# Start-up loads, warm-up and first three weight units reworked; attention step schedule shifted

A Trainium2 kernel in raw Bass, reviewed for correctness before it was run.

## The reference

~~~python
import jax, jax.numpy as jnp
from jax import lax
import numpy as np
D_MODEL = 2048
BATCH = 1
SEQ = 256
DEPTH = 2
N_MIXERS = 2
EPS = 1e-6
CHUNK = 128
GMLP_WIDTH = D_MODEL
GMLP_GROUP = 128
GMLP_GROUPS = GMLP_WIDTH // GMLP_GROUP
HEAD_DIM = 128
HEADS_PER_GROUP = D_MODEL // 256
DILATION_CONFIGS = ((128, 1), (512, 4), (2048, 16))
N_DIL = len(DILATION_CONFIGS)
ATTN_WIDTH = HEADS_PER_GROUP * HEAD_DIM
QKV_WIDTH = 3 * N_DIL * ATTN_WIDTH
ROT_DIM = HEAD_DIM // 4
ROPE_THETA = 500000.0
FFN_DIM = 5632
CONV_WIDTH = 3
kernel_name = "hybrid_gmlp_dilated_attn_convffn"
def rms_norm(x, g):
    xf = x.astype(jnp.float32)
    y = xf * lax.rsqrt(jnp.mean(xf * xf, axis=-1, keepdims=True) + EPS)
    return (y * g.astype(jnp.float32)).astype(x.dtype)
def layer_norm(x, g, b):
    xf = x.astype(jnp.float32)
    mu = jnp.mean(xf, axis=-1, keepdims=True)
    xc = xf - mu
    var = jnp.mean(xc * xc, axis=-1, keepdims=True)
    y = xc * lax.rsqrt(var + EPS) * g.astype(jnp.float32) + b.astype(jnp.float32)
    return y.astype(x.dtype)
def rotary_tables(seq):
    pos = jnp.arange(seq, dtype=jnp.float32)
    inv = jnp.float32(ROPE_THETA) ** (-jnp.arange(0, ROT_DIM, 2, dtype=jnp.float32) / ROT_DIM)
    ang = pos[:, None] * inv[None, :]
    return jnp.cos(ang), jnp.sin(ang)
def apply_partial_rope(t, cos, sin):
    half = ROT_DIM // 2
    c = cos[None, :, None, None, :].astype(t.dtype)
    s = sin[None, :, None, None, :].astype(t.dtype)
    t1 = t[..., :half]
    t2 = t[..., half:ROT_DIM]
    return jnp.concatenate([t1 * c - t2 * s, t1 * s + t2 * c, t[..., ROT_DIM:]], axis=-1)
def gmlp_chunk_mixer(h, w_in, ln_g, ln_b, w_s, b_s, w_out):
    B, S, _ = h.shape
    z = jax.nn.gelu(h @ w_in)
    u, v = jnp.split(z, 2, axis=-1)
    v = layer_norm(v, ln_g, ln_b)
    vc = v.reshape(B, S // CHUNK, CHUNK, GMLP_GROUPS, GMLP_GROUP)
    causal = jnp.tril(jnp.ones((CHUNK, CHUNK), dtype=bool))
    ws = jnp.where(causal[None], w_s, 0).astype(v.dtype)
    mixed = jnp.einsum('gts,bnsgc->bntgc', ws, vc) + b_s.T[None, None, :, :, None].astype(v.dtype)
    return (u * mixed.reshape(B, S, GMLP_WIDTH)) @ w_out
def dilated_group_attention(q, k, v, window, dilation):
    B, S, H, E = q.shape
    d = dilation
    wb = window // dilation
    L = S // d
    nb = -(-L // wb)
    Lp = nb * wb
    pad_end = ((0, 0), (0, Lp - L), (0, 0), (0, 0), (0, 0))
    pad_front = ((0, 0), (wb, 0), (0, 0), (0, 0), (0, 0))
    def strided(t):
        return jnp.pad(t.reshape(B, L, d, H, E), pad_end)
    def context(t):
        tp = jnp.pad(t, pad_front).reshape(B, nb + 1, wb, d, H, E)
        return jnp.concatenate([tp[:, :-1], tp[:, 1:]], axis=2)
    qb = strided(q).reshape(B, nb, wb, d, H, E)
    kc = context(strided(k))
    vc = context(strided(v))
    s = jnp.einsum('bnqrhe,bnkrhe->bnrhqk', qb, kc).astype(jnp.float32) * (HEAD_DIM ** -0.5)
    qi = jnp.arange(wb)[:, None]
    kj = jnp.arange(2 * wb)[None, :]
    dist = wb + qi - kj
    band = (dist >= 0) & (dist <= wb)
    key_sub = jnp.arange(nb)[:, None] * wb - wb + jnp.arange(2 * wb)[None, :]
    mask = band[None] & (key_sub >= 0)[:, None, :]
    s = jnp.where(mask[None, :, None, None], s, -jnp.inf)
    m = jnp.max(s, axis=-1, keepdims=True)
    p = jnp.exp(s - m)
    den = jnp.sum(p, axis=-1, keepdims=True)
    lse = (m + jnp.log(den))[..., 0]
    o = jnp.einsum('bnrhqk,bnkrhe->bnqrhe', p / den, vc.astype(jnp.float32))
    o = o.reshape(B, Lp, d, H, E)[:, :L].reshape(B, S, H, E)
    lse = jnp.transpose(lse, (0, 1, 4, 2, 3)).reshape(B, Lp, d, H)[:, :L].reshape(B, S, H)
    return o, lse
def dilated_attention_mixer(h, w_qkv, w_o, cos, sin):
    B, S, _ = h.shape
    qkv = (h @ w_qkv).reshape(B, S, 3, N_DIL, HEADS_PER_GROUP, HEAD_DIM)
    q = apply_partial_rope(qkv[:, :, 0], cos, sin)
    k = apply_partial_rope(qkv[:, :, 1], cos, sin)
    v = qkv[:, :, 2]
    outs, lses = [], []
    for g, (window, dilation) in enumerate(DILATION_CONFIGS):
        o_g, l_g = dilated_group_attention(q[:, :, g], k[:, :, g], v[:, :, g], window, dilation)
        outs.append(o_g)
        lses.append(l_g)
    wts = jax.nn.softmax(jnp.stack(lses), axis=0)
    o = jnp.einsum('gbsh,gbshe->bshe', wts, jnp.stack(outs))
    return o.reshape(B, S, ATTN_WIDTH).astype(h.dtype) @ w_o
def conv_ffn(h, w_gate, w_up, conv_w, conv_b, w_down):
    g = h @ w_gate
    g = lax.conv_general_dilated(
        g, conv_w[:, None, :].astype(g.dtype), window_strides=(1,),
        padding=[(CONV_WIDTH - 1, 0)], dimension_numbers=('NWC', 'WIO', 'NWC'),
        feature_group_count=FFN_DIM) + conv_b.astype(g.dtype)
    return (jax.nn.silu(g) * (h @ w_up)) @ w_down
def setup_inputs(seed: int = 0) -> dict:
    key = jax.random.key(seed)
    ks = jax.random.split(key, 24)
    n_a = (DEPTH + 1) // 2
    n_b = DEPTH // 2
    f32 = jnp.float32
    def dense(k, shape, fan_in):
        return jax.random.normal(k, shape, f32) * (fan_in ** -0.5)
    def gain(k, shape):
        return 1.0 + 0.02 * jax.random.normal(k, shape, f32)
    return {
        "x": jax.random.normal(ks[0], (BATCH, SEQ, D_MODEL), f32),
        "a_ln": gain(ks[1], (n_a, D_MODEL)),
        "a_w_in": dense(ks[2], (n_a, D_MODEL, 2 * GMLP_WIDTH), D_MODEL),
        "a_sgu_ln_g": gain(ks[3], (n_a, GMLP_WIDTH)),
        "a_sgu_ln_b": 0.02 * jax.random.normal(ks[4], (n_a, GMLP_WIDTH), f32),
        "a_w_s": dense(ks[5], (n_a, GMLP_GROUPS, CHUNK, CHUNK), CHUNK),
        "a_b_s": gain(ks[6], (n_a, GMLP_GROUPS, CHUNK)),
        "a_w_out": dense(ks[7], (n_a, GMLP_WIDTH, D_MODEL), GMLP_WIDTH),
        "b_ln": gain(ks[8], (n_b, D_MODEL)),
        "b_w_qkv": dense(ks[9], (n_b, D_MODEL, QKV_WIDTH), D_MODEL),
        "b_w_o": dense(ks[10], (n_b, ATTN_WIDTH, D_MODEL), ATTN_WIDTH),
        "ffn_ln": gain(ks[11], (DEPTH, D_MODEL)),
        "ffn_w_gate": dense(ks[12], (DEPTH, D_MODEL, FFN_DIM), D_MODEL),
        "ffn_w_up": dense(ks[13], (DEPTH, D_MODEL, FFN_DIM), D_MODEL),
        "ffn_conv_w": dense(ks[14], (DEPTH, CONV_WIDTH, FFN_DIM), CONV_WIDTH),
        "ffn_conv_b": 0.02 * jax.random.normal(ks[15], (DEPTH, FFN_DIM), f32),
        "ffn_w_down": dense(ks[16], (DEPTH, FFN_DIM, D_MODEL), FFN_DIM),
        "final_ln": gain(ks[17], (D_MODEL,)),
    }
def reference(x, a_ln, a_w_in, a_sgu_ln_g, a_sgu_ln_b, a_w_s, a_b_s, a_w_out,
              b_ln, b_w_qkv, b_w_o, ffn_ln, ffn_w_gate, ffn_w_up, ffn_conv_w,
              ffn_conv_b, ffn_w_down, final_ln):
    cos, sin = rotary_tables(x.shape[1])
    h = x
    for i in range(DEPTH):
        j = i // N_MIXERS
        if i % N_MIXERS == 0:
            h = h + gmlp_chunk_mixer(rms_norm(h, a_ln[j]), a_w_in[j], a_sgu_ln_g[j],
                                     a_sgu_ln_b[j], a_w_s[j], a_b_s[j], a_w_out[j])
        else:
            h = h + dilated_attention_mixer(rms_norm(h, b_ln[j]), b_w_qkv[j], b_w_o[j], cos, sin)
        h = h + conv_ffn(rms_norm(h, ffn_ln[i]), ffn_w_gate[i], ffn_w_up[i],
                         ffn_conv_w[i], ffn_conv_b[i], ffn_w_down[i])
    return rms_norm(h, final_ln)
_drawn_inputs = setup_inputs
def setup_inputs(seed=0):
    import zlib
    import numpy as np
    out = dict(_drawn_inputs(seed))
    spreads = {}
    factors = {'a_ln': 3.035,
     'a_sgu_ln_g': 7.091,
     'a_sgu_ln_b': 6.998,
     'a_b_s': 4.583,
     'b_ln': 8.0,
     'ffn_ln': 3.277,
     'ffn_conv_b': 4.669,
     'final_ln': 2.82}
    for name, (base, spread) in spreads.items():
        noise = np.random.default_rng([zlib.crc32(name.encode()), seed]).standard_normal(out[name].shape)
        drawn = base * np.exp(spread * noise) if base else spread * noise
        out[name] = __import__('jax').numpy.asarray(drawn.astype(out[name].dtype))
    for name, factor in factors.items():
        out[name] = (out[name] * factor).astype(out[name].dtype)
    return out
~~~

## The kernel before

This version passed the check below.

Parts that the change does not touch are left out, as marked.

~~~python
from contextlib import ExitStack
import numpy as np
import concourse.bass as bass
from concourse import mybir
F32 = mybir.dt.float32
F32R = mybir.dt.float32r
BF16 = mybir.dt.bfloat16
U16 = mybir.dt.uint16
ACT = mybir.ActivationFunctionType
ALU = mybir.AluOpType
AX_X = mybir.AxisListType.X
P = 128
S = 256
D = 2048
KT = D // P
FFN = 5632
FB = FFN // P
HEADS = 8
GROUPS = 3
E = 128
CHUNK = 128
EPS = 1e-6
ROT = E // 4
HALF = ROT // 2
THETA = 500000.0
DILATIONS = ((128, 1), (512, 4), (2048, 16))
MASKED = -1e30
UT = 8
RING = 4
AHEAD = 2
UC = UT * P
U_V = 0
U_U = U_V + KT * KT // UT
U_AO = U_U + KT * KT // UT
U_F0 = U_AO + KT * KT // UT
U_D0 = U_F0 + 2 * FB * KT // UT
U_QKV = U_D0 + KT * FB // UT
V_TILES = 4
V_BLOCKS = HEADS * GROUPS // V_TILES
V_UNITS = V_TILES * KT // UT
V_FIRST = V_BLOCKS - 2
QK_BLOCKS = 2 * GROUPS * HEADS // V_TILES
U_HEADS = U_QKV + V_FIRST * V_UNITS
HEAD_STEPS = (QK_BLOCKS + 2) * V_UNITS
U_VLAST = U_HEADS + QK_BLOCKS * V_UNITS
U_WO = U_HEADS + HEAD_STEPS
U_F1 = U_WO + KT * HEADS // UT
U_D1 = U_F1 + 2 * FB * KT // UT
UNITS = U_D1 + KT * FB // UT
P_AO = 0
P_F0 = P_AO + KT // 2
P_D0 = P_F0
P_QKV = P_D0 + KT // 2
P_WO = P_QKV
P_F1 = P_WO + KT // 2
P_D1 = P_F1
X_LOADS = KT // 2
BESIDE = 2
ABREAST = 3
HALVED = 2
SQUARED_EARLY = {4: 0, 5: 1, 8: 2, 10: 3}
SQUARED_AT = {10: (4, 5), 11: (6, 7)}
COLS = 4 * P
BLOCKS = D // COLS
BLOCK_UNITS = KT * 4 // UT
V_ORDER = [(c, n) for n in range(BESIDE) for c in range(ABREAST)] + \
    [(c, n) for c in range(ABREAST) for n in range(BESIDE, BLOCK_UNITS)] + \
    [(c, n) for c in range(ABREAST, BLOCKS) for n in range(BLOCK_UNITS)]
V_DONE = [1 + max(u for u, (b, _) in enumerate(V_ORDER) if b == c) for c in range(BLOCKS)]
X_UNITS = [V_ORDER.index((0, n)) for n in range(BLOCK_UNITS)]
OPENING = X_UNITS[-1] + 1
SKEW = 32
LINE = 256
LAST_UNITS = FB * 4 // UT
ENDING = RING
MIX_AT = {12: 0, 16: 1, 21: 2, 28: 3}
WS_HIGH_AT = range(24, 28)
V_HIGH_AT = (10, 12, 14, 17)
V_LOW_AT = (11, 13, 15, 20)
U_GATE_AT = (17, 19, 25, 32)
U_CUT_AT = (18, 21, 26, 32)
U_SET_AT = (22, 25, 30, 36)
AO_SPLIT = ((0, range(6)), (1, range(4)), (0, range(6, 8)), (1, range(4, 8)), (2, range(8)), (3, range(8)))
AO_ORDER = [(c, n) for c, ns in AO_SPLIT for n in ns]
AO_DONE = [1 + max(u for u, (b, _) in enumerate(AO_ORDER) if b == c) for c in range(BLOCKS)]
R_U = 0
R_AO = R_U + BLOCKS
R_D0 = R_AO + BLOCKS
R_QK = R_D0 + BLOCKS
ROW_TURNS = 4 * 16
SET_AFTER = 4
H_CUT_AT = (9, 4, 4, 4)
H_TURN_AT = (11, 6, 6, 6)
H_SET_AT = (20, 18, 18, 18)
F_UNITS = 4 * KT // UT
F_BLOCKS = 2 * FB // 4
F_ORDER = [(0, n) for n in range(6)] + [(1, 0), (1, 1), (0, 6), (0, 7)] + [(1, n) for n in range(2, F_UNITS)]
F_MEAN_AT = 9
F_CUTS = 2 * F_BLOCKS
F_TURNS = 4 * 16
LEAD = F_UNITS + AHEAD + RING
FIRST_TURNS_AT = {4: (0, 0), 5: (0, 1), 6: (1, 0), 7: (1, 1)}
TURNS_AT = {2: (0, 0), 3: (0, 1), 5: (1, 0), 6: (1, 1)}
BY_DMA = HEADS - 2
SCORED_AT = [24 * (n // 2) + (23, 35)[n % 2] for n in range(HEADS - 1)] + [103]
ATTEND_AT = [SCORED_AT[n] + 14 for n in range(BY_DMA - 1)] + [106]
QR_AT = [24 * (n // 2) + (15, 23)[n % 2] for n in range(HEADS)]
VS_AT = [SCORED_AT[n] + 6 for n in range(BY_DMA)] + [106]
P_TURNS = 4 * 16
LOW_LATER = 3
C_BLN = 0
C_FLN = KT
C_CONV = 3 * KT
VECS = C_CONV + 2 * 4 * FB
GAINS = {1: C_FLN, 2: C_BLN, 3: C_FLN + KT}
NORM_PAIRS = KT // 2
def pair_of(j):
    return bass.ds(2 * j, 2)
def one(c):
# ... lines 120 to 124 left out
SC = 2 * Q0
def by_parity(ap):
    return ap.rearrange("p (i r) -> p r i", r=2)
def pieces(ap):
    return ap.rearrange("p (r q i) -> p r q i", r=2, q=2)
def woven(ap):
    return ap.rearrange("p (a b) -> p b a", a=2)
def parities(ap):
    return ap.rearrange("p (r i) -> p r i", r=2)
def trunk(nc, w_stream, x_t, gain_d, vecs_d, ln_row, ws_t, bs_t, mask_d, rope_d, fin_row, out):
    with ExitStack() as ctx:
        def sb(name, shape, dt=F32):
            return ctx.enter_context(nc.sbuf_tensor(name, shape, dt))
        def sem(name):
            return ctx.enter_context(nc.semaphore(name))
        row = 2 * S * 4
        sb("lead", [P, (-(-(-nc.sbuf_base // 64) * 64) % row) // 4])
        raw = [sb(f"raw{i}", [P, UC]) for i in range(RING)]
        w_hi = [sb(f"w_hi{i}", [P, UC + LINE // 4], F32R) for i in range(RING)]
        w_lo = [sb(f"w_lo{i}", [P, UC + LINE // 4], F32R) for i in range(RING)]
        h = sb("h", [P, KT, S])
        x_at = nc.sbuf_base + SKEW
        arena_at = x_at + KT * row
        arena_bytes = FB * row + LINE
        sb("moving", [P, (KT + FB) * 2 * S + (SKEW + LINE) // 4])
        X = nc.alloc_sbuf_tensor_at("X", [P, KT, 2 * S], F32R, offset=x_at)
        assert x_at % row == SKEW and arena_at % row == SKEW
        vecs = sb("vecs", [P, VECS])
        gain = sb("gain", [P, KT])
        tok_std = sb("tok_std", [P, 2])
        tok_rinv = sb("tok_rinv", [P, 2])
        v_rows = sb("v_rows", [P, 2, BLOCKS])
        v_sum = sb("v_sum", [P, 2])
        v_shift = sb("v_shift", [P, 2])
        v_squares = sb("v_squares", [P, 2, 2])
# ... lines 160 to 163 left out
        std = std_rinv[:, 0, :]
        sums_at = nc.sbuf_base
        sums = sb("sums", [P, 2, 2 * S])
        ssum = sums[:, 0, :]
# ... lines 168 to 182 left out
        rope = sb("rope", [P, 2, 4, HALF])
        def place(name, at, shape, dt=F32):
            assert at + int(np.prod(shape[1:])) * 4 <= arena_bytes
            return nc.alloc_sbuf_tensor_at(name, shape, dt, offset=arena_at + at)
        hid = place("hid", 0, [P, FB, 2 * S], F32R)
        BLK = S * 4
        V = place("V", 0, [P, 2, D])
        U = place("U", KT * BLK, [P, 2, D])
        GX = place("GX", 2 * KT * BLK, [P, KT, 2 * S], F32R)
        at = 4 * KT * BLK
        WS = place("WS", at, [P, KT, P])
        ws_lo = place("ws_lo", at, [P, KT, P], F32R)
        v_hi_part = [place(f"v_hi_part{i}", at + (16 + 4 * i) * BLK, [P, 2, COLS], F32R) for i in range(2)]
        row_feats = [place(f"row_feats{i}", at + (8 + 4 * i) * BLK, [P, 4, S]) for i in range(2)]
        V_lo = place("V_lo", 0, [P, 2, D], F32R)
        ws_hi_parts = [place(f"ws_hi_part{c}", (36, 38, 46)[c] * BLK, [P, 4, P], F32R) for c in range(BLOCKS - 1)]
        v_junk = place("v_junk", 2 * KT * BLK, [P, D // 2])
        ln_gain = place("ln_gain", 3 * KT * BLK, [P, D])
        ln_bias = place("ln_bias", 3 * KT * BLK + D * 4, [P, D])
        warm_r = place("warm_r", 2 * KT * BLK, [P, 2 * S], F32R)
        warm_b = place("warm_b", 2 * KT * BLK + 2 * BLK, [P, 2 * S], BF16)
        OX = place("OX", 0, [P, HEADS, 2 * S], F32R)
        at = HEADS * 2 * BLK
        QK = [place(f"QK{i}", at + i * 6 * BLK, [P, GROUPS, 2, S]) for i in range(2)]
        at += 12 * BLK
        VA = place("VA", at, [P, 2, HEADS * GROUPS * E])
        at += 2 * HEADS * GROUPS * E * 4
        qk_rows = place("qk_rows", at, [P, 2, COLS])
        at += 4 * BLK
        sm = place("sm", at, [P, SC])
        pt = [place(f"pt{i}", at + (1 + i) * SC * 4, [P, 2, S]) for i in range(2)]
        p_hi = [place(f"p_hi{i}", at + (1 + i) * SC * 4 + 2 * BLK, [P, 2, S], F32R) for i in range(2)]
        mask = place("mask", at + 3 * SC * 4, [P, SC])
        at += 4 * SC * 4
        down_feats = [nc.alloc_sbuf_tensor_at(f"down_feats{i}", [P, 4, S], F32, offset=x_at + (12 + 2 * i) * row)
# ... lines 218 to 222 left out
        QR = [place(f"QR{i}", at + i * 4 * BLK, [P, 2, 2 * S], F32R) for i in range(2)]
# ... lines 224 to 226 left out
        VS = [place(f"VS{i}", at + i * 2 * BLK, [P, 2, 2, E], F32R) for i in range(2)]
        Z = nc.alloc_sbuf_tensor_at("Z", [P, 2, D], F32, offset=x_at)
        y_junk = nc.alloc_sbuf_tensor_at("y_junk", [P, 2, COLS], F32, offset=x_at + 2 * D * 4)
        planes = nc.alloc_sbuf_tensor_at("planes", [P, 2, 4, S], U16, offset=x_at + 2 * D * 4 + 2 * COLS * 4)
        fin_gain = nc.alloc_sbuf_tensor_at("fin_gain", [P, D], F32, offset=x_at + 3 * D * 4)
        ws_hi_parts.append(nc.alloc_sbuf_tensor_at("ws_hi_part3", [P, 4, P], F32R, offset=sums_at + 2 * S * 4))
        acc = [ctx.enter_context(nc.psum_tensor(f"acc{i}", [P, 2, 2 * S], F32)) for i in range(2)]
        sc_ps = ctx.enter_context(nc.psum_tensor("sc_ps", [P, 3, 512], F32))
        sc_flat = sc_ps[:, :, :].rearrange("p b c -> p (b c)")
        misc = ctx.enter_context(nc.psum_tensor("misc", [P, 512], F32))
        v_acc = [acc[0], acc[1], sc_ps, acc[1]]
        mix_banks = [[sc_ps[:, 0, :], sc_ps[:, 1, :]], [sc_ps[:, 2, :], misc[:, :]]]
        out_ps = [sc_ps[:, 2, 0:S], misc[:, 0:S]]
        score_parts = ((0, Q0, 0), (Q0, SC, Q0))
        raw_landed = [sem(f"raw_landed{i}") for i in range(RING)]
        raw_half = [sem(f"raw_half{i}") for i in range(HALVED)]
        hi_half = sem("hi_half")
        lo_half = sem("lo_half")
        gain_landed = sem("gain_landed")
        vecs_landed = sem("vecs_landed")
        ln_landed = sem("ln_landed")
        x_landed = [sem(f"x_landed{i}") for i in range(X_LOADS)]
        ws_landed = sem("ws_landed")
        bs_landed = sem("bs_landed")
        mask_landed = sem("mask_landed")
# ... lines 252 to 255 left out
        units_done = sem("units_done")
        warm_set = sem("warm_set")
        cleared = sem("cleared")
        ident_set = sem("ident_set")
        ws_masked = sem("ws_masked")
# ... lines 261 to 392 left out
        def turned_of(t, g):
            return p_turns[:, t, P * (2 * g - 1):2 * P * g]
        def token_runs(tile):
            return tile[:, :, :].rearrange("p t (n q) -> p t n q", n=2)
        def sm_plane(r):
# ... lines 398 to 404 left out
        def vec(c):
            return vecs[:, c:c + 1]
        def placed(tiles, slot, u, a=0, b=UC):
            turned = u < U_WO or u >= U_F1
            at = SKEW // 4 if turned else 0
# ... lines 410 to 412 left out
        def pair_tiles(u):
            i = X_UNITS.index(u)
            return 2 * i, 2 * i + 1
        def first_v(h_):
            return VA[:, :, E * GROUPS * h_:E * (GROUPS * h_ + 1)]
        block = ctx.enter_context(nc.Block())
        @block.sync
        def _(sp):
            def load(u, q, slot):
                sp.dma_start(raw[slot][:, :], w_stream[u, :, :]).then_inc(raw_landed[slot], 16)
            def load_x(i):
                sp.dma_start(h[:, 2 * i:2 * i + 2, :], x_t[:, 2 * i:2 * i + 2, :]).then_inc(x_landed[i], 16)
            for u in range(RING):
                if u in X_UNITS:
                    load_x(X_UNITS.index(u))
                if u < HALVED:
                    sp.dma_start(raw[u][:, 0:UC // 2], w_stream[u, :, 0:UC // 2]).then_inc(raw_half[u], 16)
                    sp.dma_start(raw[u][:, UC // 2:UC], w_stream[u, :, UC // 2:UC]).then_inc(raw_landed[u], 16)
                else:
                    load(u, 0, u)
            for u in range(RING, OPENING):
                if u in X_UNITS:
                    load_x(X_UNITS.index(u))
                sp.wait_ge(lo_ready, u + 1 - RING)
                load(u, u // RING, u % RING)
            sp.dma_start(vecs[:, :], vecs_d).then_inc(vecs_landed, 16)
            def next_unit(u):
                sp.wait_ge(lo_ready, u + 1 - RING)
                load(u, None, u % RING)
            def loads(first, last):
                with sp.Fori(first // RING, last // RING) as q:
                    for slot in range(RING):
                        sp.wait_ge(lo_ready, RING * q + (slot + 1 - RING))
                        load(RING * q + slot, q, slot)
            def turn_planes(layer, b, p, r):
                sp.wait_ge(f_cut, F_CUTS * layer + 2 * b + r + 1)
                if b > 0:
                    sp.wait_ge(gu_set, 4 * b + (4 * F_BLOCKS * layer + 2 * p - 2))
                for t in range(2):
                    a = 2 * P * p
                    sp.dma_start(f_turned[p][r][:, :, P * t:P * (t + 1)],
                                 turned_planes[r][:, t, a:a + 2 * P].rearrange("p (g f) -> p g f", g=2),
                                 transpose=True).then_inc(f_landed[layer][p], 16)
            def turn_head(h_, r):
                sp.wait_ge(p_cut, 2 * h_ + r + 1)
                wait_pos(sp, p_set, 2 * h_)
                for t in range(2):
                    sp.dma_start(p_landing[r][:, t, :].rearrange("p (n q) -> p n q", n=4),
                                 p_planes[:, r, 2 * S * t:2 * S * (t + 1)].rearrange("p (n q) -> p n q", n=4),
                                 transpose=True).then_inc(p_landed[h_ % 2], 16)
            def turn_rows(n, r):
                sp.wait_ge(row_cut, 2 * n + r + 1)
                wait_pos(sp, row_set, 2 * n)
                for t in range(2):
                    sp.dma_start(row_planes[r][:, :, P * t:P * (t + 1)],
                                 turned_planes[r][:, t, :].rearrange("p (g f) -> p g f", g=4),
                                 transpose=True).then_inc(row_landed, 16)
            def loads_and_turns(at, turns):
                for n, u in turns:
# ... lines 472 to 515 left out
            def store(t, half):
                cols = slice(D // 2 * half, D // 2 * (half + 1))
                sp.dma_start(out[P * t:P * (t + 1), cols], Z[:, t, cols]).then_inc(out_written, 16)
            for t in range(2):
                for half in range(2):
                    sp.wait_ge(y_out_dve[t], half + 1)
                    sp.wait_ge(y_out_act[t], half + 1)
                    store(t, half)
            sp.wait_ge(out_written, 4 * 16)
        @block.gpsimd
        def _(pool):
            nc.gpsimd.memset(mean_w[:, :], 1.0 / D).then_inc(cleared, 1)
            nc.gpsimd.memset(eps[:, :], EPS).then_inc(cleared, 1)
            nc.gpsimd.memset(gu[:, :, 0:2], 0.0).then_inc(cleared, 1)
            nc.gpsimd.memset(ident[:, :], 0.0).then_inc(cleared, 1)
            pool.wait_ge(cleared, 4)
            nc.gpsimd.affine_select(out=ident[:, :], in_=ident[:, :], compare_op=ALU.not_equal, fill=1.0,
                                    base=0, pattern=[[-1, P]], channel_multiplier=1).then_inc(ident_set, 1)
            def norm_sums(n, pairs):
                pool.wait_ge(ms_ready, n)
                if n == 2:
                    pool.wait_ge(f_cut, F_CUTS)
                if n == 3:
                    pool.wait_ge(attended, BY_DMA)
                nc.gpsimd.memset(ssum[:, :], 0.0).then_inc(ss_clear, 1)
                pool.wait_ge(ss_clear, n + 1)
                with pool.Fori(0, pairs) as i:
                    pool.wait_ge(squared, pairs * (n - 1) + 1 + i)
                    pool.wait_ge(ss_added, pairs * n + i)
                    nc.gpsimd.tensor_tensor(ssum[:, :], ssum[:, :], sq[:, :, :].rearrange("p a b -> p (a b)"),
                                            ALU.add).then_inc(ss_added, 1)
                pool.wait_ge(ss_added, pairs * (n + 1))
                nc.gpsimd.tensor_tensor(ssum[:, 0:S], ssum[:, 0:S], ssum[:, S:2 * S], ALU.add).then_inc(ss_folded, 1)
            nc.gpsimd.memset(ssum[:, :], 0.0).then_inc(ss_clear, 1)
            pool.wait_ge(ss_clear, 1)
            pool.wait_ge(units_done, U_V + OPENING + 1)
            pool.dma_start(WS[:, :, :], ws_t).then_inc(ws_landed, 16)
            pool.wait_ge(units_done, U_V + OPENING + 5)
            pool.dma_start(ws_bias[:, :], bs_t).then_inc(bs_landed, 16)
            pool.wait_ge(units_done, U_V + 2 * BLOCK_UNITS + 3)
            pool.dma_start(ln_gain[:, :], ln_row[0:1, :].partition_broadcast(P)).then_inc(ln_landed, 16)
            pool.wait_ge(ws_landed, 16)
            nc.gpsimd.affine_select(out=WS[:, :, :], in_=WS[:, :, :], compare_op=ALU.is_ge, fill=0.0,
                                    base=0, pattern=[[0, KT], [1, P]], channel_multiplier=-1).then_inc(ws_masked, 1)
            pool.wait_ge(units_done, U_V + 3 * BLOCK_UNITS)
            pool.dma_start(ln_bias[:, :], ln_row[1:2, :].partition_broadcast(P)).then_inc(ln_landed, 16)
            for c in range(BLOCKS):
                pool.wait_ge(ws_high, c + 1)
                nc.gpsimd.tensor_tensor(ws_lo[:, 4 * c:4 * c + 4, :], WS[:, 4 * c:4 * c + 4, :], ws_hi_parts[c][:, :, :],
                                        ALU.subtract).then_inc(ws_low, 1)
            norm_sums(1, KT // 2)
            norm_sums(2, KT // 2)
            pool.wait_ge(units_done, U_QKV)
            pool.dma_start(rope[:, :, :], rope_d).then_inc(rope_landed, 16)
            pool.dma_start(mask[:, :], mask_d).then_inc(mask_landed, 16)
            pool.wait_ge(p_set, 2 * BY_DMA)
            nc.gpsimd.memset(gu[:, :, 0:2], 0.0).then_inc(cleared, 1)
            norm_sums(3, KT // 2)
            pool.wait_ge(units_done, U_D1)
            pool.dma_start(fin_gain[:, :], fin_row.partition_broadcast(P)).then_inc(fin_landed, 16)
        @block.scalar
        def _(act):
            def split_step(first, s, rounds=0):
# ... lines 579 to 581 left out
                wait_pos(act, units_done, RING * rounds + (c + 1 - RING))
                nc.scalar.activation(placed(w_hi, slot, exact(c, rounds)), raw[slot][:, :], ACT.Copy).then_inc(hi_ready, 1)
            def settled():
                act.wait_ge(vecs_landed, 16)
            def square_pair(n, pr):
                wait_pos(act, ss_added, NORM_PAIRS * n + pr)
                nc.scalar.activation(sq[:, :, :], h[:, pair_of(pr), :], ACT.Square).then_inc(squared, 1)
            def norm_high(n, pr):
                settled()
# ... lines 591 to 638 left out
            def h_turn(c, n):
# ... lines 640 to 644 left out
                act.dma_start(turned_planes[r][:, t, P * k:P * (k + 1)], planes[:, r, k, P * t:P * (t + 1)],
                              transpose=True).then_inc(h_turned[c], 16)
            def y_square(c, t):
                n = 2 * c + t
# ... lines 649 to 692 left out
                    if k == (2 if first else 0):
                        f_evac(layer, u0, b, i)
                    if not isinstance(i, int) or b > 0:
                        f_stage(layer, 4 * i + (2 * b - 2 + k // 4), k % 4)
            def token_root(n):
                act.wait_ge(ms_ready, n + 1)
                act.wait_ge(cleared, 4)
                nc.scalar.activation(tok_std[:, :], misc[:, S:S + 2], ACT.Sqrt, bias=eps[:, :]).then_inc(tok_rms, 1)
            def ffn(layer, u0, ud, pd):
                for s in range(4, F_UNITS):
                    split_step(u0, s)
                    if layer == 0:
                        block_norm(1, P_AO, BLOCKS - 1, s)
# ... lines 706 to 729 left out
                        h_turn(c, 2 * k)
                        h_turn(c, 2 * k + 1)
                nc.scalar.activation(std[:, 0:1], eps[:, :], ACT.Sqrt).then_inc(rms_ready, 1)
                for t in range(2):
                    y_square(BLOCKS - 1, t)
                    y_out(t)
            act.dma_start(gain[:, :], gain_d).then_inc(gain_landed, 16)
            act.wait_ge(cleared, 4)
            nc.scalar.activation(std[:, 0:1], eps[:, :], ACT.Copy).then_inc(rms_ready, 1)
            act.wait_ge(gain_landed, 16)
            def x_high(kt):
                act.wait_ge(x_landed[kt // 2], 16)
                nc.scalar.activation(X[:, kt, 0:S], h[:, kt, :], ACT.Copy, scale=gain[:, kt:kt + 1]).then_inc(x_hi, 1)
            def x_square(i):
                wait_pos(act, ss_added, i - 1)
                nc.scalar.activation((tsum, hc)[i % 2][:, :, :], h[:, pair_of(i), :], ACT.Square).then_inc(x_squared, 1)
            x_high(0)
            for u in range(HALVED):
                act.wait_ge(raw_half[u], 16)
                nc.scalar.activation(placed(w_hi, u, u, 0, UC // 2), raw[u][:, 0:UC // 2], ACT.Copy).then_inc(hi_half, 1)
                if u == 0:
                    x_high(1)
                act.wait_ge(raw_landed[u], 16)
                nc.scalar.activation(placed(w_hi, u, u, UC // 2, UC), raw[u][:, UC // 2:UC], ACT.Copy).then_inc(hi_ready, 1)
            for u in range(HALVED, OPENING):
                if u in X_UNITS:
                    for kt in pair_tiles(u):
                        x_high(kt)
# ... lines 758 to 760 left out
            for s in range(OPENING - AHEAD, BLOCKS * BLOCK_UNITS + 4):
                split_step(U_V, s)
                for i in SQUARED_AT.get(s, ()):
                    x_square(i)
                if s == BLOCK_UNITS + 5:
                    act.wait_ge(ms_ready, 1)
                    act.wait_ge(cleared, 4)
                    nc.scalar.activation(tok_std[:, :], misc[:, S:S + 2], ACT.Sqrt, bias=eps[:, :]).then_inc(tok_rms, 1)
                if s == BLOCK_UNITS + 6:
                    v_evac(0, 0)
                    v_evac(0, 1)
                for c in range(1, BLOCKS):
                    if s in (V_DONE[c], V_DONE[c] + 1):
# ... lines 774 to 778 left out
            for k in range(4, KT * KT // UT + 4):
                split_step(U_U, k)
                if k < 7:
                    v_square(k - 3)
                if k == 8:
                    act.wait_ge(v_var_ready, 1)
                    act.wait_ge(cleared, 4)
                    nc.scalar.activation(v_std[:, :], v_var[:, :], ACT.Sqrt, bias=eps[:, :], scale=1.0 / D)\
                        .then_inc(v_std_ready, 1)
                if k % BLOCK_UNITS == 0:
                    u_evac(k // BLOCK_UNITS - 1)
                for c in range(BLOCKS - 1):
                    if k == U_SET_AT[c] + 1:
# ... lines 792 to 891 left out
        def _(dve):
# ... lines 893 to 899 left out
            def x_low(n, pr):
                for b in range(2):
# ... lines 902 to 905 left out
                    nc.vector.scalar_tensor_tensor(to, source, vecs[:, one(GAINS[n] + 2 * pr + b)], high,
                                                   ALU.mult, ALU.subtract).then_inc(x_ready, 1)
            def add_to_h(blocks_, source, done, summed, halves):
                dve.wait_ge(units_done, done)
                to = tsum[:, 0:source.shape[1], :]
                nc.vector.tensor_tensor(to, h[:, blocks_, :], source[:, :, 0:S], ALU.add).then_inc(half_added, 1)
                dve.wait_ge(half_added, halves + 1)
                nc.vector.tensor_tensor(h[:, blocks_, :], to, source[:, :, S:2 * S], ALU.add).then_inc(pair_summed, 1)
            def residual(n, pair, pr, s, done):
# ... lines 915 to 979 left out
                        f_cut_plane(layer, b, i, at)
            def token_inverse(n):
                dve.wait_ge(tok_rms, n + 1)
                nc.vector.reciprocal(tok_rinv[:, :], tok_std[:, :]).then_inc(tok_rinv_ready, 1)
            def ffn(layer, u0, ud, pd):
                if layer:
                    dve.wait_ge(cleared, 5)
                for s in range(4, F_UNITS):
                    split_step(u0, s)
                    if layer == 0:
                        product_rows(1, R_AO + BLOCKS - 1, P_AO, BLOCKS - 1, U_F0, s)
                for b in range(2):
                    f_block(layer, u0, b)
# ... lines 993 to 1055 left out
                        nc.vector.tensor_scalar(y_bias[:, :], y_part[:, :], 1.0 / D, EPS, ALU.mult, ALU.add)\
                            .then_inc(y_biased, 1)
                for t in range(2):
                    y_add(BLOCKS - 1, t)
                    y_out(t)
            nc.vector.memset(conv[:, :], 0.0).then_inc(hid_ready, 1)
            nc.vector.memset(warm_r[:, :].bitcast(F32), 0.0).then_inc(warm_set, 1)
            nc.vector.memset(warm_b[:, :], 0.0).then_inc(warm_set, 1)
            dve.wait_ge(gain_landed, 16)
            def first_low(kt):
                dve.wait_ge(x_hi, kt + 1)
                nc.vector.scalar_tensor_tensor(X[:, kt, S:2 * S], h[:, kt, :], gain[:, kt:kt + 1], X[:, kt, 0:S],
                                               ALU.mult, ALU.subtract).then_inc(x_ready, 1)
            def add_square(i):
                dve.wait_ge(x_squared, i + 1)
# ... lines 1071 to 1076 left out
            for u in range(HALVED):
# ... lines 1078 to 1083 left out
                nc.vector.tensor_tensor(placed(w_lo, u, u, UC // 2, UC), raw[u][:, UC // 2:UC],
                                        placed(w_hi, u, u, UC // 2, UC), ALU.subtract).then_inc(lo_ready, 1)
            for u in range(HALVED, OPENING):
                if u in X_UNITS:
# ... lines 1088 to 1170 left out
            def rotate(j):
# ... lines 1172 to 1181 left out
                nc.vector.tensor_tensor(rotated(0, ROT), rotated(0, ROT), rope_part[:, :, :, :], ALU.add).then_inc(roped, 1)
            def set_qk(j, r):
                dve.wait_ge(row_landed, ROW_TURNS * (R_QK + j + 1))
                parts = list(qk_set(j, r))
# ... lines 1186 to 1221 left out
            def max_scores(h_):
                for t, (a, b, _) in enumerate(score_parts):
                    dve.wait_ge(masked, 2 * h_ + t + 1)
                    nc.vector.reduce_max(nmax[:, t:t + 1], sm[:, a:b], AX_X, negate=True).then_inc(maxed, 1)
            def normalize(h_):
                dve.wait_ge(exped, 2 * h_ + 2)
# ... lines 1228 to 1236 left out
            def step(w):
# ... lines 1238 to 1241 left out
                for j in range(QK_BLOCKS):
                    k = w - V_UNITS * (j + 1)
                    if k == 1:
                        rotate(j)
                    if k == 2:
                        dve.wait_ge(roped, j + 1)
                        cut_rows(R_QK + j, qk_plane)
                    if k in (5, 6):
                        set_qk(j, k - 5)
                for h_ in range(HEADS):
                    k = w - SCORED_AT[h_]
                    if k == 1:
                        mask_scores(h_)
                    if k == 2:
                        max_scores(h_)
                    if k == 4:
                        normalize(h_)
                    if w == QR_AT[h_] + 1:
                        qk_low(h_)
                    if h_ < BY_DMA:
# ... lines 1262 to 1306 left out
        def _(pe):
# ... lines 1308 to 1322 left out
            def token_unit(u, slot, banks, moving, k0, k_tiles, needs=None, kind=None):
                kind = u if kind is None else kind
                pe.wait_ge(lo_ready, u + 1)
                for j in range(2):
# ... lines 1327 to 1331 left out
                    for t in range(2):
                        bank = banks[:, t, :]
                        xh, xl = moving[:, kt, P * t:P * (t + 1)], moving[:, kt, S + P * t:S + P * (t + 1)]
                        nc.tensor.matmul(bank, xh, hi, start=(kt == 0), stop=False)
                        nc.tensor.matmul(bank, xl, hi, start=False, stop=False)
                        op = nc.tensor.matmul(bank, xh, lo, start=False, stop=(kt == k_tiles - 1))
                op.then_inc(units_done, 1)
            def first_unit(u):
                for j in range(2):
                    hi = woven(placed(w_hi, u, u, COLS * j, COLS * (j + 1)))
                    lo = woven(placed(w_lo, u, u, COLS * j, COLS * (j + 1)))
                    halves = [(acc[u][:, t, :], X[:, j, P * t:P * (t + 1)], X[:, j, S + P * t:S + P * (t + 1)])
                              for t in range(2)]
                    pe.wait_ge((hi_half, hi_ready)[j], u + 1)
                    pe.wait_ge(x_hi, j + 1)
                    for bank, xh, xl in halves:
                        nc.tensor.matmul(bank, xh, hi, start=(j == 0), stop=False)
                    pe.wait_ge(x_ready, j + 1)
                    for bank, xh, xl in halves:
                        nc.tensor.matmul(bank, xl, hi, start=False, stop=False)
                    pe.wait_ge((lo_half, lo_ready)[j], u + 1)
                    for bank, xh, xl in halves:
                        op = nc.tensor.matmul(bank, xh, lo, start=False, stop=False)
                op.then_inc(units_done, 1)
            def two_pairs(u, pair, moving, k_tiles, needs=None, after=None):
# ... lines 1357 to 1423 left out
            def first_down():
                hid_made_to(0, FB - 5)
                for c in range(BLOCKS):
# ... lines 1427 to 1430 left out
                    for n in range(LAST_UNITS):
                        def needs(kt, c=c):
                            if c == 0 and kt >= FB - 4:
                                hid_made_to(0, kt)
                        u = U_D0 + LAST_UNITS * c + n
                        token_unit(u, u % RING, acc[c % 2], hid, 2 * n, FB, needs)
            pe.wait_ge(warm_set, 2)
            for n, (tile, cols) in enumerate(((warm_r, 512),) * 8):
                nc.tensor.matmul(acc[1][:, 1, 0:cols], tile[:, 0:P], tile[:, 0:cols], start=True, stop=True)
            pe.wait_ge(cleared, 4)
            pe.wait_ge(ident_set, 1)
            for u, (c, n) in enumerate(V_ORDER):
                if c == ABREAST and n == 0:
                    pe.wait_ge(v_gelued, 4)
                if u < HALVED:
                    first_unit(u)
                else:
                    token_unit(U_V + u, u % RING, v_acc[c], X, 2 * n, KT, normed_ready(0) if c == 0 else None)
                if u == BLOCK_UNITS + 4:
                    token_mean_square(0, lambda t: ssum[:, P * t:P * (t + 1)])
# ... lines 1451 to 1582 left out
            out_part(2, early)
            pe.wait_ge(o_ready, HEADS - 1)
            for n in range(3):
                out_part(n, [HEADS - 2])
            pe.wait_ge(o_ready, HEADS)
            for n in range(3):
                out_part(n, [HEADS - 1]).then_inc(units_done, 1)
            multiply(U_WO + 3, 3, out_tiles(3, range(HEADS)))
            with pe.Fori(1, KT // 4) as i:
# ... lines 1592 to 1601 left out
def stream(a_w_in, a_w_out, b_w_qkv, b_w_o, gate, up, down):
# ... lines 1603 to 1617 left out
    return np.concatenate([weave(units[:U_WO]), units[U_WO:U_F1], weave(units[U_F1:])])
def columns(v):
    return v.reshape(-1, P).T
def rope_table():
# ... lines 1622 to 1625 left out
def mask_table():
    out = []
    for qt in range(2):
        for window, dilation in DILATIONS:
            for keys in [np.arange(r, S, 2) for r in range(2) if dilation % 2 or r == qt]:
                dist = np.arange(qt, S, 2)[:, None] - keys[None, :]
                seen = (dist >= 0) & (dist <= window) & (dist % dilation == 0)
                out.append(np.where(seen, np.float32(0), np.float32(MASKED)))
    return np.concatenate([out[4 * qt + n] for qt in range(2) for n in (0, 2, 1, 3)], 1).astype(np.float32)
def kernel(x, a_ln, a_w_in, a_sgu_ln_g, a_sgu_ln_b, a_w_s, a_b_s, a_w_out, b_ln, b_w_qkv, b_w_o,
           ffn_ln, ffn_w_gate, ffn_w_up, ffn_conv_w, ffn_conv_b, ffn_w_down, final_ln):
    import concourse.bacc as bacc
    from concourse.bass_utils import run_bass_kernel_spmd
    f = np.asarray
    conv = [columns(v) for layer in range(2) for v in (*f(ffn_conv_w)[layer], f(ffn_conv_b)[layer])]
    arrays = {
        "w_stream": stream(f(a_w_in)[0], f(a_w_out)[0], f(b_w_qkv)[0], f(b_w_o)[0],
                           f(ffn_w_gate), f(ffn_w_up), f(ffn_w_down)),
        "x_t": f(x)[0].T.reshape(KT, P, S).transpose(1, 0, 2),
        "gain_d": columns(f(a_ln)[0]),
        "vecs_d": np.concatenate([columns(f(v)) for v in (b_ln[0], ffn_ln[0], ffn_ln[1])] + conv, 1),
        "ln_row": np.stack([f(a_sgu_ln_g)[0], f(a_sgu_ln_b)[0]]),
        "ws_t": f(a_w_s)[0].transpose(2, 0, 1),
        "bs_t": f(a_b_s)[0].T,
        "mask_d": mask_table(),
        "rope_d": rope_table(),
        "fin_row": f(final_ln).reshape(1, -1),
    }
    nc = bacc.Bacc("TRN2", target_bir_lowering=False, num_devices=1)
    arrays = {name: np.ascontiguousarray(a) for name, a in arrays.items()}
    args = [nc.dram_tensor(name, a.shape, F32, kind="ExternalInput").ap() for name, a in arrays.items()]
    out = nc.dram_tensor("out", (S, D), F32, kind="ExternalOutput").ap()
# ... lines 1658 to 1661 left out
~~~

## The change

The change shortens the start of the kernel. The first norm's gain travels in the same DMA as the first pair of input tiles, the first half-unit of weights is issued from the scalar queue, and three opening weight units are split in halves instead of two. The tensor engine warms up on `mean_w`, so the separate warm-up tiles and their memsets go away. In the attention phase the QK tiles are assembled one step later, with the query/key splits and the even heads' scores moved to match, so that the vector engine waits less for the transposing DMAs.

~~~diff
--- before.py
+++ after.py
@@ -56,9 +56,9 @@
 P_D1 = P_F1
 X_LOADS = KT // 2
 BESIDE = 2
 ABREAST = 3
-HALVED = 2
+HALVED = 3
 SQUARED_EARLY = {4: 0, 5: 1, 8: 2, 10: 3}
 SQUARED_AT = {10: (4, 5), 11: (6, 7)}
 COLS = 4 * P
 BLOCKS = D // COLS
@@ -101,11 +101,11 @@
 LEAD = F_UNITS + AHEAD + RING
 FIRST_TURNS_AT = {4: (0, 0), 5: (0, 1), 6: (1, 0), 7: (1, 1)}
 TURNS_AT = {2: (0, 0), 3: (0, 1), 5: (1, 0), 6: (1, 1)}
 BY_DMA = HEADS - 2
-SCORED_AT = [24 * (n // 2) + (23, 35)[n % 2] for n in range(HEADS - 1)] + [103]
+SCORED_AT = [24 * (n // 2) + (24, 35)[n % 2] for n in range(HEADS - 2)] + [96, 103]
 ATTEND_AT = [SCORED_AT[n] + 14 for n in range(BY_DMA - 1)] + [106]
-QR_AT = [24 * (n // 2) + (15, 23)[n % 2] for n in range(HEADS)]
+QR_AT = [24 * (n // 2) + (16, 24)[n % 2] for n in range(HEADS)]
 VS_AT = [SCORED_AT[n] + 6 for n in range(BY_DMA)] + [106]
 P_TURNS = 4 * 16
 LOW_LATER = 3
 C_BLN = 0
@@ -130,28 +130,30 @@
 def woven(ap):
     return ap.rearrange("p (a b) -> p b a", a=2)
 def parities(ap):
     return ap.rearrange("p (r i) -> p r i", r=2)
-def trunk(nc, w_stream, x_t, gain_d, vecs_d, ln_row, ws_t, bs_t, mask_d, rope_d, fin_row, out):
+def trunk(nc, w_stream, x_t, vecs_d, ln_row, ws_t, bs_t, mask_d, rope_d, fin_row, out):
     with ExitStack() as ctx:
         def sb(name, shape, dt=F32):
             return ctx.enter_context(nc.sbuf_tensor(name, shape, dt))
         def sem(name):
             return ctx.enter_context(nc.semaphore(name))
         row = 2 * S * 4
-        sb("lead", [P, (-(-(-nc.sbuf_base // 64) * 64) % row) // 4])
+        sb("lead", [P, ((-(-(-nc.sbuf_base // 64) * 64) - KT * 4) % row) // 4])
+        gain_at = nc.sbuf_base
+        gain = sb("gain", [P, KT])
+        h = sb("h", [P, KT, S])
+        gain_and_pair = nc.alloc_sbuf_tensor_at("gain_and_pair", [P, KT + 2 * S], F32, offset=gain_at)
         raw = [sb(f"raw{i}", [P, UC]) for i in range(RING)]
         w_hi = [sb(f"w_hi{i}", [P, UC + LINE // 4], F32R) for i in range(RING)]
         w_lo = [sb(f"w_lo{i}", [P, UC + LINE // 4], F32R) for i in range(RING)]
-        h = sb("h", [P, KT, S])
         x_at = nc.sbuf_base + SKEW
         arena_at = x_at + KT * row
         arena_bytes = FB * row + LINE
         sb("moving", [P, (KT + FB) * 2 * S + (SKEW + LINE) // 4])
         X = nc.alloc_sbuf_tensor_at("X", [P, KT, 2 * S], F32R, offset=x_at)
         assert x_at % row == SKEW and arena_at % row == SKEW
         vecs = sb("vecs", [P, VECS])
-        gain = sb("gain", [P, KT])
         tok_std = sb("tok_std", [P, 2])
         tok_rinv = sb("tok_rinv", [P, 2])
         v_rows = sb("v_rows", [P, 2, BLOCKS])
         v_sum = sb("v_sum", [P, 2])
@@ -198,10 +200,8 @@
         ws_hi_parts = [place(f"ws_hi_part{c}", (36, 38, 46)[c] * BLK, [P, 4, P], F32R) for c in range(BLOCKS - 1)]
         v_junk = place("v_junk", 2 * KT * BLK, [P, D // 2])
         ln_gain = place("ln_gain", 3 * KT * BLK, [P, D])
         ln_bias = place("ln_bias", 3 * KT * BLK + D * 4, [P, D])
-        warm_r = place("warm_r", 2 * KT * BLK, [P, 2 * S], F32R)
-        warm_b = place("warm_b", 2 * KT * BLK + 2 * BLK, [P, 2 * S], BF16)
         OX = place("OX", 0, [P, HEADS, 2 * S], F32R)
         at = HEADS * 2 * BLK
         QK = [place(f"QK{i}", at + i * 6 * BLK, [P, GROUPS, 2, S]) for i in range(2)]
         at += 12 * BLK
@@ -241,9 +241,8 @@
         raw_landed = [sem(f"raw_landed{i}") for i in range(RING)]
         raw_half = [sem(f"raw_half{i}") for i in range(HALVED)]
         hi_half = sem("hi_half")
         lo_half = sem("lo_half")
-        gain_landed = sem("gain_landed")
         vecs_landed = sem("vecs_landed")
         ln_landed = sem("ln_landed")
         x_landed = [sem(f"x_landed{i}") for i in range(X_LOADS)]
         ws_landed = sem("ws_landed")
@@ -420,14 +419,17 @@
         def _(sp):
             def load(u, q, slot):
                 sp.dma_start(raw[slot][:, :], w_stream[u, :, :]).then_inc(raw_landed[slot], 16)
             def load_x(i):
-                sp.dma_start(h[:, 2 * i:2 * i + 2, :], x_t[:, 2 * i:2 * i + 2, :]).then_inc(x_landed[i], 16)
+                at = KT + 2 * S * i
+                sp.dma_start(h[:, pair_of(i), :].rearrange("p k s -> p (k s)"), x_t[:, at:at + 2 * S]).then_inc(x_landed[i], 16)
+            sp.dma_start(gain_and_pair[:, :], x_t[:, 0:KT + 2 * S]).then_inc(x_landed[0], 16)
             for u in range(RING):
-                if u in X_UNITS:
+                if u in X_UNITS[1:]:
                     load_x(X_UNITS.index(u))
                 if u < HALVED:
-                    sp.dma_start(raw[u][:, 0:UC // 2], w_stream[u, :, 0:UC // 2]).then_inc(raw_half[u], 16)
+                    if u > 0:
+                        sp.dma_start(raw[u][:, 0:UC // 2], w_stream[u, :, 0:UC // 2]).then_inc(raw_half[u], 16)
                     sp.dma_start(raw[u][:, UC // 2:UC], w_stream[u, :, UC // 2:UC]).then_inc(raw_landed[u], 16)
                 else:
                     load(u, 0, u)
             for u in range(RING, OPENING):
@@ -523,13 +525,13 @@
                     store(t, half)
             sp.wait_ge(out_written, 4 * 16)
         @block.gpsimd
         def _(pool):
-            nc.gpsimd.memset(mean_w[:, :], 1.0 / D).then_inc(cleared, 1)
+            nc.gpsimd.memset(mean_w[:, :], 1.0 / D).then_inc(warm_set, 1)
             nc.gpsimd.memset(eps[:, :], EPS).then_inc(cleared, 1)
             nc.gpsimd.memset(gu[:, :, 0:2], 0.0).then_inc(cleared, 1)
             nc.gpsimd.memset(ident[:, :], 0.0).then_inc(cleared, 1)
-            pool.wait_ge(cleared, 4)
+            pool.wait_ge(cleared, 3)
             nc.gpsimd.affine_select(out=ident[:, :], in_=ident[:, :], compare_op=ALU.not_equal, fill=1.0,
                                     base=0, pattern=[[-1, P]], channel_multiplier=1).then_inc(ident_set, 1)
             def norm_sums(n, pairs):
                 pool.wait_ge(ms_ready, n)
@@ -695,9 +697,9 @@
                     if not isinstance(i, int) or b > 0:
                         f_stage(layer, 4 * i + (2 * b - 2 + k // 4), k % 4)
             def token_root(n):
                 act.wait_ge(ms_ready, n + 1)
-                act.wait_ge(cleared, 4)
+                act.wait_ge(cleared, 3)
                 nc.scalar.activation(tok_std[:, :], misc[:, S:S + 2], ACT.Sqrt, bias=eps[:, :]).then_inc(tok_rms, 1)
             def ffn(layer, u0, ud, pd):
                 for s in range(4, F_UNITS):
                     split_step(u0, s)
@@ -732,12 +734,11 @@
                 nc.scalar.activation(std[:, 0:1], eps[:, :], ACT.Sqrt).then_inc(rms_ready, 1)
                 for t in range(2):
                     y_square(BLOCKS - 1, t)
                     y_out(t)
-            act.dma_start(gain[:, :], gain_d).then_inc(gain_landed, 16)
-            act.wait_ge(cleared, 4)
+            act.dma_start(raw[0][:, 0:UC // 2], w_stream[0, :, 0:UC // 2]).then_inc(raw_half[0], 16)
+            act.wait_ge(cleared, 3)
             nc.scalar.activation(std[:, 0:1], eps[:, :], ACT.Copy).then_inc(rms_ready, 1)
-            act.wait_ge(gain_landed, 16)
             def x_high(kt):
                 act.wait_ge(x_landed[kt // 2], 16)
                 nc.scalar.activation(X[:, kt, 0:S], h[:, kt, :], ACT.Copy, scale=gain[:, kt:kt + 1]).then_inc(x_hi, 1)
             def x_square(i):
@@ -763,9 +764,9 @@
                 for i in SQUARED_AT.get(s, ()):
                     x_square(i)
                 if s == BLOCK_UNITS + 5:
                     act.wait_ge(ms_ready, 1)
-                    act.wait_ge(cleared, 4)
+                    act.wait_ge(cleared, 3)
                     nc.scalar.activation(tok_std[:, :], misc[:, S:S + 2], ACT.Sqrt, bias=eps[:, :]).then_inc(tok_rms, 1)
                 if s == BLOCK_UNITS + 6:
                     v_evac(0, 0)
                     v_evac(0, 1)
@@ -781,9 +782,9 @@
                 if k < 7:
                     v_square(k - 3)
                 if k == 8:
                     act.wait_ge(v_var_ready, 1)
-                    act.wait_ge(cleared, 4)
+                    act.wait_ge(cleared, 3)
                     nc.scalar.activation(v_std[:, :], v_var[:, :], ACT.Sqrt, bias=eps[:, :], scale=1.0 / D)\
                         .then_inc(v_std_ready, 1)
                 if k % BLOCK_UNITS == 0:
                     u_evac(k // BLOCK_UNITS - 1)
@@ -982,9 +983,9 @@
                 dve.wait_ge(tok_rms, n + 1)
                 nc.vector.reciprocal(tok_rinv[:, :], tok_std[:, :]).then_inc(tok_rinv_ready, 1)
             def ffn(layer, u0, ud, pd):
                 if layer:
-                    dve.wait_ge(cleared, 5)
+                    dve.wait_ge(cleared, 4)
                 for s in range(4, F_UNITS):
                     split_step(u0, s)
                     if layer == 0:
                         product_rows(1, R_AO + BLOCKS - 1, P_AO, BLOCKS - 1, U_F0, s)
@@ -1058,11 +1059,8 @@
                 for t in range(2):
                     y_add(BLOCKS - 1, t)
                     y_out(t)
             nc.vector.memset(conv[:, :], 0.0).then_inc(hid_ready, 1)
-            nc.vector.memset(warm_r[:, :].bitcast(F32), 0.0).then_inc(warm_set, 1)
-            nc.vector.memset(warm_b[:, :], 0.0).then_inc(warm_set, 1)
-            dve.wait_ge(gain_landed, 16)
             def first_low(kt):
                 dve.wait_ge(x_hi, kt + 1)
                 nc.vector.scalar_tensor_tensor(X[:, kt, S:2 * S], h[:, kt, :], gain[:, kt:kt + 1], X[:, kt, 0:S],
                                                ALU.mult, ALU.subtract).then_inc(x_ready, 1)
@@ -1245,10 +1243,10 @@
                         rotate(j)
                     if k == 2:
                         dve.wait_ge(roped, j + 1)
                         cut_rows(R_QK + j, qk_plane)
-                    if k in (5, 6):
-                        set_qk(j, k - 5)
+                    if k in (6, 7):
+                        set_qk(j, k - 6)
                 for h_ in range(HEADS):
                     k = w - SCORED_AT[h_]
                     if k == 1:
                         mask_scores(h_)
@@ -1339,9 +1337,9 @@
             def first_unit(u):
                 for j in range(2):
                     hi = woven(placed(w_hi, u, u, COLS * j, COLS * (j + 1)))
                     lo = woven(placed(w_lo, u, u, COLS * j, COLS * (j + 1)))
-                    halves = [(acc[u][:, t, :], X[:, j, P * t:P * (t + 1)], X[:, j, S + P * t:S + P * (t + 1)])
+                    halves = [(v_acc[u][:, t, :], X[:, j, P * t:P * (t + 1)], X[:, j, S + P * t:S + P * (t + 1)])
                               for t in range(2)]
                     pe.wait_ge((hi_half, hi_ready)[j], u + 1)
                     pe.wait_ge(x_hi, j + 1)
                     for bank, xh, xl in halves:
@@ -1433,12 +1431,12 @@
                             if c == 0 and kt >= FB - 4:
                                 hid_made_to(0, kt)
                         u = U_D0 + LAST_UNITS * c + n
                         token_unit(u, u % RING, acc[c % 2], hid, 2 * n, FB, needs)
-            pe.wait_ge(warm_set, 2)
-            for n, (tile, cols) in enumerate(((warm_r, 512),) * 8):
-                nc.tensor.matmul(acc[1][:, 1, 0:cols], tile[:, 0:P], tile[:, 0:cols], start=True, stop=True)
-            pe.wait_ge(cleared, 4)
+            pe.wait_ge(warm_set, 1)
+            for n in range(9):
+                nc.tensor.matmul(acc[1][:, 1, 0:P], mean_w[:, :], mean_w[:, :], start=True, stop=True)
+            pe.wait_ge(cleared, 3)
             pe.wait_ge(ident_set, 1)
             for u, (c, n) in enumerate(V_ORDER):
                 if c == ABREAST and n == 0:
                     pe.wait_ge(v_gelued, 4)
@@ -1640,10 +1638,9 @@
     conv = [columns(v) for layer in range(2) for v in (*f(ffn_conv_w)[layer], f(ffn_conv_b)[layer])]
     arrays = {
         "w_stream": stream(f(a_w_in)[0], f(a_w_out)[0], f(b_w_qkv)[0], f(b_w_o)[0],
                            f(ffn_w_gate), f(ffn_w_up), f(ffn_w_down)),
-        "x_t": f(x)[0].T.reshape(KT, P, S).transpose(1, 0, 2),
-        "gain_d": columns(f(a_ln)[0]),
+        "x_t": np.concatenate([columns(f(a_ln)[0]), f(x)[0].T.reshape(KT, P, S).transpose(1, 0, 2).reshape(P, KT * S)], 1),
         "vecs_d": np.concatenate([columns(f(v)) for v in (b_ln[0], ffn_ln[0], ffn_ln[1])] + conv, 1),
         "ln_row": np.stack([f(a_sgu_ln_g)[0], f(a_sgu_ln_b)[0]]),
         "ws_t": f(a_w_s)[0].transpose(2, 0, 1),
         "bs_t": f(a_b_s)[0].T,
~~~

## The check

The check is the build for the chip, then a run in the instruction-level simulator with its race detector on. The run must end, and the outputs must be finite and agree with the reference within bounds. The ways it can end:

A. it passes
B. a data race: two accesses to the same memory (SBUF, PSUM or DRAM) that nothing orders, a PSUM bank conflict among them
C. a semaphore race: a wait that different increments can meet, or an increment or clear that is not ordered with a wait and can change what the wait sees
D. deadlock or hang: instructions wait on each other for ever, whether the build finds the cycle, the simulator stops, or the run times out
E. NaN or inf turns up in an output or on the way
F. wrong values: finite, but they differ from the reference by more than the check allows
G. a read of memory that was never written or still holds another tile's data, or an access out of bounds
H. the build refuses the kernel: no space, an operand or instruction that the hardware rules do not allow, or a check of the builder such as low-precision accumulation
I. the chip stops the program with an error

## The review, before the run

**Gain joined with x.** `lead` now ends 64 bytes below a multiple of `row`. `gain` takes those 64 bytes (KT = 16 floats) and `h` follows on the row boundary. `gain_and_pair` covers 16 + 512 floats, which is exactly `gain` and `h[:, 0:2, :]`.
- The host array puts `columns(a_ln)` first and then x as `(P, KT * S)`. `at = KT + 2 * S * i` therefore matches `pair_of(i)`.
- X_UNITS is [0, 3, 6, 7, 8, 9, 10, 11]. Pair 0 comes from the joint DMA and pair 1 from `X_UNITS[1:]` at u = 3. The rest come in the second loop, so each pair is loaded once.
- ScalarE reads `gain` after `act.wait_ge(x_landed[kt // 2], 16)`, and kt = 0 comes first. VectorE reads it after `x_hi`, which ScalarE raises after that wait. Removing `gain_landed` loses no ordering.
- `trunk`'s parameters and the `arrays` order both drop `gain_d`.

**Layout.** `raw`, `w_hi`, `w_lo` and `h` total 67584 bytes, or 33 rows. Moving `h` forward keeps `x_at % row == SKEW`. Space grows only if the old `lead` was empty; otherwise the 64 bytes come out of the padding.

**Three halved units.** V_ORDER begins (0,0), (1,0), (2,0), so unit 2 is block 2 over tiles 0 and 1.
- `first_unit` now uses `v_acc[u]`, giving `sc_ps[:, t, :]` for u = 2, the banks `token_unit` used before. `acc[2]` would have been out of range.
- `hi_half` and `hi_ready` each rise once per unit in ScalarE's HALVED loop. VectorE's loop raises `lo_ready`, and its hidden first-half lines should raise `lo_half`. Waits of u + 1 up to 3 are met.
- `raw_landed[2]` still gets 16 for the first load. The reload at u = 6 waits `lo_ready` 3, which follows both engines' reads.
- `raw[0]`'s first half arrives from the scalar queue on `raw_half[0]`, a semaphore with one writer. The reload at u = 4 is ordered through `hi_half` and `lo_ready`.

**Warm-up and `cleared`.** `mean_w` alone raises `warm_set` to 1, and the tensor engine waits for that. `cleared` now counts eps, gu and ident, which is 3. The second gu memset makes 4, matching `dve.wait_ge(cleared, 4)`. All visible waits moved together; a hidden wait before attention left at 4 would deadlock, since the fourth increment comes only late in attention. The nine matmuls need `mean_w` to be a [P, P] tile. Its declaration is hidden, and a narrower tile would be refused at the build. Their output in `acc[1]` is overwritten by `first_unit(1)` with `start=True` on the same in-order engine; the Trainium skill's PSUM page says such a matmul clears the bank's written bits and overwrites.

**Attention schedule.** `set_qk(j)` falls at 8(j+1)+6 and +7.
- Block 0 is set at 14 and 15, and QR of head 0 is at 16. Block 1 is set at 22 and 23; QR of head 1 and scores of head 0 are at 24. Block 2 is set at 30 and 31, and head 1 is scored at 35.
- Cut j+1 comes at 8(j+1)+10, still after set j. `turn_rows` also waits on `row_set`.
- SCORED_AT becomes 24, 35, 48, 59, 72, 83, 96, 103. The gaps are 11 and 13 instead of 12, and the last is 7.
- Slots used two heads later (QK, QR) keep margins above ten steps.

**Least trusted place.** The tail: `set_qk(11, 1)` is at step 103, the step in which head 7 is scored. In VectorE's `step` the block loop runs before the head loop, and `mask_scores(7)` comes only at 104. If VectorE's split runs two units ahead, its step 103 needs only units through 101, so a tensor engine waiting in step 103 does not close a cycle. Head 6 must release `sm` before head 7's mask, now one step tighter. It normalizes at 100, leaving room, but the transposes of heads 6 and 7 are in hidden lines.

Numerics are unchanged: the same products and splits, with only warm-up data discarded.

A 82%, B 4%, C 2%, D 5%, E 1%, F 2%, G 1%, H 3%, I 0%

Forecast: A

## The result

The version read memory that it had not written, or went out of bounds.

~~~text
RuntimeError: Attempt to read data for sbuf tensor h (id: 8) accessed memory that's potentially conflicting with
  - gain_and_pair_49 (line 145, 
~~~

## The repair

A later version passed the same check. Against the failing version:

~~~diff
--- before.py
+++ after.py
@@ -133,22 +133,21 @@
     return ap.rearrange("p (r i) -> p r i", r=2)
 def trunk(nc, w_stream, x_t, vecs_d, ln_row, ws_t, bs_t, mask_d, rope_d, fin_row, out):
     with ExitStack() as ctx:
         def sb(name, shape, dt=F32):
             return ctx.enter_context(nc.sbuf_tensor(name, shape, dt))
         def sem(name):
             return ctx.enter_context(nc.semaphore(name))
         row = 2 * S * 4
         sb("lead", [P, ((-(-(-nc.sbuf_base // 64) * 64) - KT * 4) % row) // 4])
-        gain_at = nc.sbuf_base
-        gain = sb("gain", [P, KT])
-        h = sb("h", [P, KT, S])
-        gain_and_pair = nc.alloc_sbuf_tensor_at("gain_and_pair", [P, KT + 2 * S], F32, offset=gain_at)
+        gain_h = sb("gain_h", [P, KT + KT * S])
+        gain = gain_h[:, 0:KT]
+        h = gain_h[:, KT:KT + KT * S].rearrange("p (k s) -> p k s", k=KT)
         raw = [sb(f"raw{i}", [P, UC]) for i in range(RING)]
         w_hi = [sb(f"w_hi{i}", [P, UC + LINE // 4], F32R) for i in range(RING)]
         w_lo = [sb(f"w_lo{i}", [P, UC + LINE // 4], F32R) for i in range(RING)]
         x_at = nc.sbuf_base + SKEW
         arena_at = x_at + KT * row
         arena_bytes = FB * row + LINE
         sb("moving", [P, (KT + FB) * 2 * S + (SKEW + LINE) // 4])
         X = nc.alloc_sbuf_tensor_at("X", [P, KT, 2 * S], F32R, offset=x_at)
         assert x_at % row == SKEW and arena_at % row == SKEW
@@ -415,20 +414,20 @@
         def first_v(h_):
             return VA[:, :, E * GROUPS * h_:E * (GROUPS * h_ + 1)]
         block = ctx.enter_context(nc.Block())
         @block.sync
         def _(sp):
             def load(u, q, slot):
                 sp.dma_start(raw[slot][:, :], w_stream[u, :, :]).then_inc(raw_landed[slot], 16)
             def load_x(i):
                 at = KT + 2 * S * i
-                sp.dma_start(h[:, pair_of(i), :].rearrange("p k s -> p (k s)"), x_t[:, at:at + 2 * S]).then_inc(x_landed[i], 16)
-            sp.dma_start(gain_and_pair[:, :], x_t[:, 0:KT + 2 * S]).then_inc(x_landed[0], 16)
+                sp.dma_start(gain_h[:, at:at + 2 * S], x_t[:, at:at + 2 * S]).then_inc(x_landed[i], 16)
+            sp.dma_start(gain_h[:, 0:KT + 2 * S], x_t[:, 0:KT + 2 * S]).then_inc(x_landed[0], 16)
             for u in range(RING):
                 if u in X_UNITS[1:]:
                     load_x(X_UNITS.index(u))
                 if u < HALVED:
                     if u > 0:
                         sp.dma_start(raw[u][:, 0:UC // 2], w_stream[u, :, 0:UC // 2]).then_inc(raw_half[u], 16)
                     sp.dma_start(raw[u][:, UC // 2:UC], w_stream[u, :, UC // 2:UC]).then_inc(raw_landed[u], 16)
                 else:
                     load(u, 0, u)
~~~

## Why

The fault is that the first input pair is written under one tensor name and read under another. These lines lay out the memory:

- `gain = sb("gain", [P, KT])`, 16 floats or 64 bytes per partition
- `h = sb("h", [P, KT, S])`, directly behind it
- `gain_and_pair = nc.alloc_sbuf_tensor_at("gain_and_pair", [P, KT + 2 * S], F32, offset=gain_at)`, 16 + 512 = 528 floats or 2112 bytes from the start of `gain`

The third line makes a separate tensor that covers all of `gain` and `h[:, 0:2, :]`. Counting from the hunk header, that line is line 145 of the failing version, the line the message gives for `gain_and_pair_49`.

The order of events is as follows. SyncE issues `sp.dma_start(gain_and_pair[:, :], x_t[:, 0:KT + 2 * S]).then_inc(x_landed[0], 16)`. This is the only load of pair 0, because the loop now calls `load_x` only for `X_UNITS[1:]` and, from unit 4 on, for later pairs. So the bytes of `h[:, 0:2, :]` are loaded as `gain_and_pair`, and in the printed code nothing writes them as `h` before they are first read (`add_to_h` does so only much later).

ScalarE then passes `act.wait_ge(x_landed[kt // 2], 16)` with kt = 0. It issues `nc.scalar.activation(X[:, kt, 0:S], h[:, kt, :], ACT.Copy, scale=gain[:, kt:kt + 1])`, the first read of `h` in the printed code. The bytes hold the right data, but the simulator has them down as `gain_and_pair`'s and refuses: "Attempt to read data for sbuf tensor h (id: 8) accessed memory that's potentially conflicting with".

Overlap alone does not trip this rule. In the version before, `X` lies over `moving`, and `V_lo` is placed at offset 0 like `V`, and that version passed. What is new in the printed code is a read of bytes that have no earlier write under the name by which they are read.

The repair allocates one tensor, `gain_h = sb("gain_h", [P, KT + KT * S])`, and makes `gain` and `h` slices of it. The joint load becomes `sp.dma_start(gain_h[:, 0:KT + 2 * S], ...)`. Write and reads now belong to one tensor, so the refusal has no ground.

The bytes, semaphore and order of instructions stay the same, so this corrects the declared ownership rather than any data movement. It is still no suppression: the load and its readers now name one tensor, and the later version passed the same check.

The change in `load_x` to `gain_h[:, at:at + 2 * S]` names the same bytes as the former rearranged slice of `h`. Nothing shown says it was needed.

The repair touches nothing else. The three halved units, the `cleared` counts, the warm-up on `mean_w` and the shifted attention steps therefore passed in the later version as they stand.

The evidence does not settle everything. The message is cut off and does not name the reading instruction. It names `h` and not `gain`, though `gain` is aliased in the same way and has no write of its own in the printed code. Whether `gain` would have been refused as well was not run.

## On a chip

No harm is to be expected on a chip; the simulator objects to the tensor names, not to the data. This rests on the code, where the load raises `x_landed[0]` by 16 and the reader waits for 16, and on the Trainium skill's SBUF page, by which an operand is a start address with steps and counts and so carries no tensor name. No chip run is shown.

## The review in hindsight

The review missed the fault at this step: "`gain_and_pair` covers 16 + 512 floats, which is exactly `gain` and `h[:, 0:2, :]`." It took equal addresses as sufficient and went on to ordering with "Removing `gain_landed` loses no ordering." Both statements are true, but neither asks under which tensor the bytes are written and under which they are read. G was given 1%.

The printed code shows the answer. After the change, `gain` has readers on ScalarE and VectorE and no write under its own name. `gain_and_pair` has one writer and no reader. `load_x(0)` is gone, so `h[:, 0:2, :]` has no write as `h` before `x_high(0)` reads it.

A comparison with the existing style would also have helped. `ssum = sums[:, 0, :]` shares memory through a slice of one tensor, while `gain_and_pair` is a separate allocation made with `alloc_sbuf_tensor_at`.

The least trusted place, the attention tail, was not at fault. Its lines are untouched by the repair and the later version passed.

## What to carry to other kernels

When a change merges loads by laying a new tensor over existing ones, list for each range of bytes the tensor name of every write and every read. A read under one name of bytes last written under an overlapping name can be refused by this simulator, as it was here, even if address, size and semaphore are right. Allocate one tensor and take the parts as slices of it, so that the DMA and its readers share one owner. With a separate overlapping allocation, check that the memory is written afresh under its new name before it is read, and that this write is ordered after the last accesses under the old name.
